# A change to a kernel

A Trainium2 kernel in raw Bass. Each change is traced through the code before it is run; then its result is given, and at the end why.

## The inputs

From the reference program:

~~~python
D_MODEL = 1024
BATCH = 1
SEQ = 256
DEPTH = 2
N_MIXERS = 2
N_MLA_LAYERS = (DEPTH + 1) // 2
N_DIL_LAYERS = DEPTH // 2
MLA_HEADS = 16
MLA_NOPE = 64
MLA_ROPE = 32
MLA_QK = MLA_NOPE + MLA_ROPE
MLA_V = 64
Q_LORA = 3 * D_MODEL // 8
KV_LORA = D_MODEL // 4
MLA_IN = Q_LORA + KV_LORA + MLA_ROPE
ROPE_THETA = 10000.0
Q_BLOCK = 128
DIL_GROUPS = ((128, 1), (512, 4), (2048, 16))
N_DIL_GROUPS = len(DIL_GROUPS)
DIL_HEADS = 16
DIL_HEAD_DIM = 64
DIL_IN = N_DIL_GROUPS * 3 * DIL_HEADS * DIL_HEAD_DIM
N_BUCKETS = 32
MAX_DISTANCE = 1024
D_FF = 4 * D_MODEL
N_MOD = 6
EPS = 1e-6
DEPTH_2 = 1
CHUNK = 64
MIX_WIDTH = D_MODEL
LRU_WIDTH = MIX_WIDTH // 2
LRU_BLOCKS = 8
LRU_BLOCK = LRU_WIDTH // LRU_BLOCKS
CONV_WIDTH = 4
LRU_C = 8.0
ATT_WIDTH = MIX_WIDTH - LRU_WIDTH
ATT_HEADS = 8
ATT_HEAD_DIM = ATT_WIDTH // ATT_HEADS
LEFT_CHUNKS = 8
BAND_CHUNKS = LEFT_CHUNKS + 1
REL_CLIP = 128
MEM_LEN = 256
MEM_HEADS = 4
MEM_HEAD_DIM = D_MODEL // MEM_HEADS
PEER_HEADS = 8
N_KEYS = 128
def setup_inputs(seed=0):
    out = dict(first_inputs(seed))
    for name, value in second_inputs(seed + 1).items():
        if name != "x":
            out[name + "_2"] = value
    return out
def setup_inputs(seed=0):
    import zlib
    import numpy as np
    out = dict(_drawn_inputs(seed))
    spreads = {}
    factors = {'norm_mix': 4.784,
     'mla_g_qa': 8.0,
     'mla_g_kva': 3.97,
     'mla_g_q': 8.0,
     'mla_g_k': 8.0,
     'dil_g_q': 8.0,
     'dil_g_k': 8.0,
     'rel_bias': 2.779,
     'conv_b_2': 2.688,
     'gate_a_b_2': 8.0,
     'gate_x_b_2': 8.0,
     'norm_grp_a_2': 3.547,
     'norm_grp_b_2': 3.643,
     'norm_cross_2': 8.0,
     'norm_mem_2': 8.0,
     'norm_ffn_2': 23.756,
     'norm_final_2': 7.937}
    for name, (base, spread) in spreads.items():
        noise = np.random.default_rng([zlib.crc32(name.encode()), seed]).standard_normal(out[name].shape)
        drawn = base * np.exp(spread * noise) if base else spread * noise
        out[name] = jnp.asarray(drawn.astype(out[name].dtype))
    for name, factor in factors.items():
        out[name] = (out[name] * factor).astype(out[name].dtype)
    return out
~~~

## The kernel

This version passes the check below. Parts that the changes do not touch are left out, as marked.

~~~python
from collections import deque
from contextlib import ExitStack
from itertools import chain
import numpy as np
import concourse.bass as bass
from concourse import mybir
ALU = mybir.AluOpType
ACT = mybir.ActivationFunctionType
F32 = mybir.dt.float32
I32 = mybir.dt.int32
U32 = mybir.dt.uint32
AX = mybir.AxisListType
# ... lines 13 to 32 left out
for _name, _n in [("ident", 128), ("ones", 128), ("blk", 128), ("invf", 16), ("lo", 1), ("eps", 1), ("iota", 128)]:
# ... lines 34 to 41 left out
class Engine:
    def __init__(self, e):
        self.e, self.known = e, {}
    def wait_ge(self, sem, value):
        if value > self.known.get(id(sem), 0):
            self.known[id(sem)] = value
            self.e.wait_ge(sem, value)
# ... lines 49 to 57 left out
def mix_order():
# ... lines 59 to 61 left out
    beside = {3: ("conv", 0), 4: ("conv", 1), 5: ("conv", 2), 6: ("conv", 3), 8: ("gates", 0), 9: ("lam", 0),
              10: ("decay", 0), 12: ("scan", 0)}
    steps = {20: 0, 21: 1, 22: 2, 23: 3, 24: 4, 25: 5, 26: 6, 27: 7, 28: 8, 29: 9}
    for i, (name, blk) in enumerate(units):
        out.append(("unit", name, blk))
        if i < 6:
            out.append(("memory", None, None))
        if i in beside:
            kind, c = beside[i]
            out.append((kind, None, c))
        if i == 14:
            out.append(("squares", "ya", None))
        if i == 15:
            out += [("sums", "ya", None), ("split", "ya", None)]
        if i in steps:
            out.append(("step", None, steps[i]))
# ... lines 78 to 81 left out
def cross_order():
    out = [("unit", "w_mem_v", 4), ("total", None, None)] + [("unit", "w_mem_v", i) for i in (5, 6, 7)]
    for i in range(8):
        out.append(("unit", "w_q_mem_2", i))
        if i in (2, 4, 6):
            out.append(("step", None, i // 2 - 1))
    out += [("step", None, 3), ("step", None, 4)]
    for i in range(8):
        out.append(("unit", "w_o_mem_2", i))
        if i in (1, 3):
            out.append(("step", None, 5 + i // 2))
    return out
# ... lines 94 to 132 stand in the diff
def plan():
    out = []
    def add(name, n, cols=1024, first=0):
        out.extend((name, first + i, cols) for i in range(n))
    add("mla_w_in", 4)
# ... lines 138 to 143 left out
    for kind, i, j in DIL_ORDER:
        if kind in ("dil_v", "dil_qk", "dil_w_o"):
# ... lines 146 to 148 left out
    for kind, name, blk in MIX_ORDER + CROSS_ORDER:
        if kind == "unit":
            add(name, 1, first=blk)
# ... lines 152 to 155 left out
PLAN = plan()
UNIT_OF = {(name, blk): u for u, (name, blk, _) in enumerate(PLAN)}
AHEAD = NSPLIT - 1
def buffers(nc, ctx):
    b = Bufs()
    count = [0]
    def sb(name, cols, dt=F32, where=ctx):
        count[0] += 1
        return where.enter_context(nc.sbuf_tensor(f"{name}_{count[0]}", [128, cols], dt))[:]
# ... lines 165 to 170 left out
    b.raw = [sb("raw", UNIT) for _ in range(NRAW)]
    b.wh = [sb("wh", UNIT, F32R) for _ in range(NSPLIT)]
    b.wl = [sb("wl", UNIT, F32R) for _ in range(NSPLIT)]
# ... lines 174 to 178 left out
    b.araw = [sb("araw", UNIT, where=lent) for _ in range(2)]
# ... lines 180 to 209 left out
    for layer in range(2):
# ... lines 211 to 213 left out
        m.sq = sb("mlp_sq", 2048, where=s)
# ... lines 215 to 219 left out
        b.mlp.append(m)
        s.close()
    m = b.dil = Bufs()
# ... lines 223 to 225 left out
    with ExitStack() as values:
        m.vtf = sb("vt", 8 * 768, where=values)
        m.vt = m.vtf.rearrange("p (c g t n) -> p c g t n", c=8, g=3, t=2)
    m.o = sb("dil_o", 8 * 768, F32R, s).rearrange("p (c x t) -> p c x t", c=8, x=3)
    m.B = sb("B", 2 * 16 * 512, where=s).rearrange("p (t h n) -> p t h n", t=2, h=16)
    m.work = sb("work", 2048, where=s)
    m.st = sb("dst", 64, where=s).rearrange("p (t s h) -> p t s h", t=2, s=2)
    with ExitStack() as early:
        m.step = sb("step", 1024, F32R, early).rearrange("p (g q) -> p g q", g=8)
        m.ot = sb("ot", 768, where=early)
# ... lines 236 to 243 stand in the diff
    m = b.mix = Bufs()
    m.memT = pair("memT", 2048, keep)
    m.memx = sb("memx", 2048, where=keep)
    m.mt = m.memx.rearrange("p (t n) -> p t n", t=2)
    m.kM = m.memx.rearrange("p (k t) -> p k t", k=8)
    m.vM = sb("vM", 2048, where=keep).rearrange("p (t n) -> p t n", t=2)
    s = ExitStack()
    m.sq = sb("mix_sq", 2048, where=s)
# ... lines 252 to 277 left out
    m.at = sb("at", 1024, where=s)
# ... lines 279 to 285 left out
    m.sq = sb("cross_sq", 2048, where=s)
# ... lines 287 to 297 left out
    tail = [m.C[:, (64 + 8 * z) * 256:] for z in range(8)]
    m.sq, m.skTf, m.tmp = tail[0][:, 0:2048], tail[1][:, 0:2048], tail[4][:, 0:768]
    m.skT = m.skTf.rearrange("p (z n) -> p z n", z=16)
    m.qP = tail[2][:, 0:4096].rearrange("p (z t) -> p z t", z=16)
    m.sc = tail[6][:, 0:4096].rearrange("p (t z n) -> p t z n", t=2, z=16)
# ... lines 303 to 337 left out
def tensor_program(e, b, S, at):
# ... lines 339 to 341 left out
    ident, ones, blk = cc(b, "ident"), cc(b, "ones"), cc(b, "blk")
# ... lines 343 to 348 left out
    def give(*name, sem, key):
        free.append((at[("bank",) + name], sem, key))
    def mm(o, l, r, start, stop, mark=None, loose=False):
        i = e.matmul(o, l, r, start=start, stop=stop, skip_group_check=loose)
        if mark:
            i.then_inc(S.pe, 1)
            n[0] += 1
            at[mark] = n[0]
# ... lines 357 to 362 left out
    def tr(o, i, mark=None):
# ... lines 364 to 392 left out
        ps = take(tag)
# ... lines 394 to 415 left out
    def norm_sums(tag, nk, sq):
        q3 = sq.rearrange("p (k t) -> p k t", k=nk)
        ps = take(tag, "sum")
# ... lines 419 to 421 left out
        give(tag, "sum", sem=S.act, key=(tag, "ms"))
    def square_sums(tag, c2, ring):
        if c2 == 0:
            take(tag, "total")
        ps = b.psum[:, at["bank", tag, "total"], :]
        pe.wait_ge(S.act, at[tag, "square", c2])
# ... lines 428 to 431 left out
        if c2 == 3:
            give(tag, "total", sem=S.act, key=(tag, "ms"))
# ... lines 434 to 437 left out
        project(tag, name, 1024, src, src_at, S.dve, after=after)
# ... lines 439 to 442 left out
        ps = b.psum[:, at["bank", tag, c // 2], :]
# ... lines 444 to 455 left out
        ps = b.psum[:, at["bank", tag, c2], :]
# ... lines 457 to 482 left out
    def attention_steps(tag, nh, scores, vals, dv, ptb, sbuf, out_sem):
# ... lines 484 to 488 left out
        def s2(h):
# ... lines 490 to 496 left out
            give(tag, "t", h, sem=S.act, key=(tag, "probT", h))
        def s3(h):
# ... lines 499 to 502 left out
            pe.wait_ge(S.act, at[tag, "probT", h])
# ... lines 504 to 521 left out
        step = attention_steps(tag, nh, *rest)
        for i in range(nh + 3):
            step(i)
    def mla():
# ... lines 526 to 555 left out
        def turned(key, x3, c0):
            ps = take(key + "T", c0)
            pe.wait_ge(S.pool, at["head", key, c0 // 8, "pool"])
            pe.wait_ge(S.dve, at["head", key, c0 // 8, "dve"])
# ... lines 560 to 596 left out
    def bias(t):
        m = b.dil
        tab = [x.rearrange("p (k e h) -> p k e h", k=4, e=3) for x in m.tabs]
        yield
        for gq in range(8):
            ps = take("bias", t, gq)
            for half in range(2):
                pe.wait_ge(S.dve, at["compare", t, gq, half])
                pe.wait_ge(S.dve, at["tabs"])
                for g in range(4):
                    c = (4 * half + g) * 64
                    for x in range(2):
                        mm(ps[:, c:c + 64], m.step[:, 4 * half + g, :], tab[x][:, :, 0, :], x == 0, x == 1,
                           mark=("bias", "all", t, gq, half) if g == 3 and x == 1 else None)
                if gq // 4 == t:
                    ps1 = take("bias", t, gq, half)
                    for g in range(4):
                        for x in range(2):
                            mm(ps1[:, g * 128:g * 128 + 128], m.step[:, 4 * half + g, :], tab[x][:, :, 1:3, :],
                               x == 0, x == 1, mark=("bias", "own", t, gq, half) if g == 3 and x == 1 else None)
                at["bias", "half", t, gq, half] = n[0]
            give("bias", t, gq, sem=S.dve, key=("bias", "out", t, gq))
            if gq // 4 == t:
                for half in range(2):
                    give("bias", t, gq, half, sem=S.dve, key=("bias", "own out", t, gq, half))
            yield
        yield
    def dilated():
        m = b.dil
        phase("dil")
        side = chain(bias(0), bias(1))
        wk = [m.work[:, i * 512:(i + 1) * 512] for i in range(4)]
        def values(blk, c2):
            g, h = blk // 8, blk % 2
# ... lines 631 to 633 left out
            j = weights("dil_v", blk)
# ... lines 635 to 637 left out
                    mm3(ps[:, t * 256:t * 256 + 256], sp(m.hh, 4 * h + k, 256, t * 128, 128),
                        wsp(j, k * 256, 256), h == 0 and t == 0 and k == 0, h == 1 and t == 1 and k == 3,
                        unit=t == 1 and k == 3, loose=True)
            if h:
                give("dv", g, c2, sem=S.act, key=("dv", "out", g, c2))
# ... lines 643 to 649 stand in the diff
            tile = slice(t * 128, t * 128 + 128)
            r0 = half * 64
            ps = take("ds", u)
            pe.wait_ge(S.dve, at["dqk", "out", c, 2])
            for g in range(3):
# ... lines 655 to 657 left out
                mm(o, q, k, True, True, mark=("dil", "scores", u) if g == 2 else None)
            give("ds", u, sem=S.dve, key=("dil", "biased", u))
        def s2(u):
            ps = take("dt", u)
            pe.wait_ge(S.dve, at["dil", "prob", u])
            for kb in range(4):
                tr(ps[:, kb * 128:kb * 128 + 128], wk[u % 3][:, kb * 128:kb * 128 + 128],
                   mark=("dil", "turned", u) if kb == 3 else None)
            give("dt", u, sem=S.act, key=("dil", "probT", u))
        def s3(u):
# ... lines 668 to 671 left out
            pe.wait_ge(S.act, at["dil", "probT", u])
            pe.wait_ge(S.act, at["dv", "out", 2, c // 2])
            r = half * 64
            for kb in range(4):
                v = m.vt[:, c, 0, kb, r:r + 64] if kb < 2 else m.vt[:, c, kb - 1, t, r:r + 64]
                mm(ps[r:r + 64, t * 128:t * 128 + 128], v, wk[3][:, kb * 128:kb * 128 + 128], kb == 0, kb == 3,
                   mark=("dil", "pv", u) if kb == 3 else None)
            if u % 4 == 3:
                give("do", c, sem=S.dve, key=("dil", "out", c))
# ... lines 681 to 687 left out
        def rows(i):
# ... lines 689 to 691 left out
            j = weights("dil_w_o", i)
            pe.wait_ge(S.dve, at["dil", "out", i])
            for c in range(8):
# ... lines 695 to 697 left out
                mm(o, w[0], x[:, 0, :], first, False, loose=True)
                mm(o, w[0], x[:, 1, :], False, False, loose=True)
                if c == 7:
                    e.matmul(o, w[1], x[:, 0, :], start=False, stop=last, skip_group_check=True).then_inc(S.unit, 1)
                else:
                    mm(o, w[1], x[:, 0, :], False, last, loose=True,
                       mark=("dil_o", "done", c // 2) if last else None)
        for kind, i, z in DIL_ORDER:
            if kind == "dil_v":
                values(i, z)
                next(side, None)
            elif kind == "biased":
                for _ in side:
# ... lines 711 to 721 left out
            elif kind == "scale":
                give("dqk", i, z, sem=S.dve, key=("dqk", "out", i, z))
# ... lines 724 to 760 left out
        step = attention_steps("chunk", 8, scores, lambda h, kb: m.v2[:, kb, h * 64:h * 64 + 64], 64, work[:, 1],
                               work[:, 0], S.act)
        side = memory()
        squares = {"ya": m.xcf, "yb": m.work[:, 0:1024]}
        for kind, name, i in MIX_ORDER:
# ... lines 766 to 785 left out
    def cross():
# ... lines 787 to 797 left out
        def values(h, kb):
# ... lines 799 to 801 left out
        step = attention_steps("mem", 4, scores, values, 256, work[:, 1], work[:, 0], S.dve)
        for kind, name, i in CROSS_ORDER:
# ... lines 804 to 870 left out
def scalar_program(e, b, S, at, d):
    ac = Engine(e)
    n = [0]
    nhi = [0]
    eps = cc(b, "eps")
    def act(o, i, f, mark=None, **kw):
        e.activation(o, i, f, **kw).then_inc(S.act, 1)
        n[0] += 1
        if mark:
            at[mark] = n[0]
        return n[0]
    def ahead(u):
        while nhi[0] <= min(u + AHEAD, len(PLAN) - 1):
# ... lines 884 to 886 left out
            e.activation(b.wh[v % NSPLIT][:, 0:cols], b.raw[v % NRAW][:, 0:cols], ACT.Copy).then_inc(S.hi, 1)
# ... lines 888 to 892 left out
    def bank(*name):
        return b.psum[:, at[("bank",) + name], :]
# ... lines 895 to 900 left out
        act(x, src, ACT.Identity, scale=scale, bias=eps, mark=(tag, "ms"))
        ac.wait_ge(S.act, n[0])
        act(y, x, ACT.Abs_reciprocal_sqrt, mark=(tag, "rs0"))
# ... lines 904 to 907 left out
    def norm_tail(tag, nk, tmp):
        ac.wait_ge(S.pe, at[tag, "sum"])
# ... lines 910 to 915 left out
    def square(tag, c2, ring, after):
# ... lines 917 to 923 left out
    def norm_x(tag, sums, shift, dst, sq, tmp, beside=None):
# ... lines 925 to 946 left out
    def attention_steps(tag, nh, scale, biased, sbuf, ptb, st, per, out):
        def step(i):
            if i < nh:
                src = sbuf[:, i % 3, :] if biased else bank(tag, "s", i)
                ac.wait_ge(S.dve, at[tag, "negmax", i])
                for t in range(2):
                    act(sbuf[:, i % 3, t * 256:t * 256 + 256], src[:, t * 256:t * 256 + 256], ACT.Exp,
                        bias=st[:, 1, i, t:t + 1], scale=scale, accum_out=st[:, 2, i, t:t + 1],
                        mark=(tag, "exp", i))
            if 0 <= i - 2 < nh:
                h = i - 2
                ac.wait_ge(S.pe, at[tag, "turned", h])
# ... lines 959 to 962 left out
    def mla():
# ... lines 964 to 968 left out
        act(b.cond, b.cond, ACT.Silu, mark=("cond",))
# ... lines 970 to 996 left out
        for c0 in (0, 2, 4):
            ac.wait_ge(S.pe, at["latT", "turned", c0])
# ... lines 999 to 1004 left out
        act(m.trig, m.trig, ACT.Sin, mark=("trig",))
        for s in range(6):
            u = unit("mla_w_qb", s)
            ac.wait_ge(S.unit, u + 1)
            act(m.q_tok[:, :, s * 256:s * 256 + 256], bank("qb", s).rearrange("p (t n) -> p t n", t=2), ACT.Copy,
                mark=("qb", "out", s))
        for s in range(4):
            u = unit("mla_w_kvb", s)
            for t in range(2):
# ... lines 1014 to 1018 left out
                act(m.k_tok[:, t, 4 * s:4 * s + 4, 0:64], p3[:, :, 0:64], ACT.Copy, mark=("kvb", "k", s, t))
            if s == 1:
                ac.wait_ge(S.dve, at["q rope"])
                act(m.sqh, m.q_tok.rearrange("p t n -> p (t n)"), ACT.Square, mark=("head", "square", "q"))
        ac.wait_ge(S.dve, at["k rope"])
        ac.wait_ge(S.act, n[0])
        act(m.kTf[:, 0:3072], m.k_flat, ACT.Square, mark=("head", "square", "k"))
        for x, key in enumerate("qk"):
            h = [m.hs[:, 128 * x + 32 * z:128 * x + 32 * z + 32] for z in range(4)]
            ac.wait_ge(S.dve, at["head", "sum", key])
            rsqrt(("head", key), h[0], 1.0 / 96, h[1], h[3])
        def turned(c0):
            ac.wait_ge(S.pe, at["qT", "turned", c0])
            act(m.qT[0:96, c0:c0 + 2, :], bank("qT", c0)[0:96].rearrange("p (c t) -> p c t", c=2), ACT.Copy,
                scale=vc(b, "g_q", 0)[0:96, :], mark=("qT", "out", c0))
        turned(0)
        turned(2)
        work = m.work.rearrange("p (z b n) -> p z b n", z=2, b=3)
        step = attention_steps("mla", 16, 96.0 ** -0.5, False, work[:, 0], work[:, 1], m.st, 4,
                               lambda c2, mark: split_out("mla", c2, m.hh, mark))
        for i in range(19):
            if i % 2 == 0 and i + 4 < 16:
                turned(i + 4)
            step(i)
        residual("mla_o", "mla_w_o", m.sqh)
    def mlp(layer, norm, sums):
        m, tag = b.mlp[layer], f"mlp{layer}"
        phase(tag)
        _, shift = shift_gain(b, layer, 3)
        norm_x(norm, sums, shift, m.hh, m.sq, m.tmp)
        for c in range(32):
            u = unit("mlp_w1", 32 * layer + c)
            if c % 2:
# ... lines 1052 to 1058 left out
                act(m.h1[0][:, c2 * 512:c2 * 512 + 512], r, ACT.Square, mark=((tag, 1), "hi", c2))
        for s in range(32):
            unit("mlp_w2", 32 * layer + s)
        for c2 in range(4):
            square((tag, 2), c2, m.rbf, ((tag, 2), "out", c2))
    def dilated():
        m = b.dil
        phase("dil")
        _, shift = shift_gain(b, 1, 0)
        norm_x("n2", ("mlp0", 2), shift, m.hh, m.work[:, 0:2048], m.vtf[:, 0:768])
        ac.wait_ge(S.dve, at["tab diff"])
# ... lines 1070 to 1085 stand in the diff
                act(m.o[:, c, 0, :], bank("do", c)[:, 0:256], ACT.Copy, mark=("dil", "o hi", c))
        for kind, i, z in DIL_ORDER:
            if kind == "dil_v":
                u = unit("dil_v", i)
                if i % 2:
# ... lines 1091 to 1093 left out
                    act(m.vt[:, 2 * z:2 * z + 2, g, :, :],
                        bank("dv", g, z).rearrange("p (t c n) -> p c t n", t=2, c=2), ACT.Copy, mark=("dv", "out", g, z))
            elif kind == "biased":
                ac.wait_ge(S.dve, at["bias", "out", 1, 7])
                ac.wait_ge(S.dve, at["bias", "own out", 1, 7, 1])
            elif kind in ("dil_qk", "dil_w_o"):
# ... lines 1100 to 1123 stand in the diff
            square("dil_o", c2, m.work, ("dil_o", "out", c2))
    def mixer2():
        m = b.mix
        phase("mix")
        norm_x("n4", ("mlp1", 2), None, m.hh, m.sq, m.tmp)
        def memory():
            ac.wait_ge(S.c_mem, 16)
            for t in range(2):
                ac.wait_ge(S.act, n[0])
                act(m.iaf, m.mt[:, t, :], ACT.Square, scale=1.0 / 32, accum_out=m.sm[:, t:t + 1])
# ... lines 1134 to 1137 left out
            for c in range(0, 8, 2):
                ac.wait_ge(S.pe, at[("memT", c), "turned", 0])
                for k in range(2):
                    act(m.memT[0][:, (c + k) * 256:(c + k) * 256 + 256],
                        bank(("memT", c), 0)[:, k * 256:k * 256 + 256], ACT.Copy, scale=vc(b, "memn", c + k),
                        mark=(("memT", c), "hi"))
                yield
        def out(c2, u):
# ... lines 1146 to 1148 left out
            if kind == "x":
                act(m.xp[:, c:c + 2, 3:259], p3, ACT.Copy, mark=tag)
            elif kind == "g":
                act(m.ge[:, c:c + 2, :], p3, ACT.Gelu_apprx_tanh, mark=tag)
            else:
                dst = m.q2 if kind == "q" else m.k2
                act(dst[:, c:c + 2, :], p3, ACT.Copy, scale=0.125 if kind == "q" else 1.0, mark=tag)
        def attended(c2, mark):
            ac.wait_ge(S.pe, at[mark])
            act(m.at[:, c2 * 512:c2 * 512 + 512], bank("chunk", "o", c2), ACT.Copy, mark=("chunk", "out", c2))
        work = m.work.rearrange("p (z b n) -> p z b n", z=2, b=3)
        step = attention_steps("chunk", 8, 1.0, True, work[:, 0], work[:, 1], m.st, 4, attended)
        side = memory()
        src = {"ya": m.Laf, "yb": m.at}
        sq = {"ya": m.xcf, "yb": m.work[:, 0:1024]}
        for kind, name, i in MIX_ORDER:
            if kind == "unit":
# ... lines 1166 to 1168 left out
                elif i % 2 and name == "w_in_2v":
                    ac.wait_ge(S.unit, u + 1)
                    act(m.v2[:, :, i // 2 * 256:i // 2 * 256 + 256],
                        bank("v2", i // 2).rearrange("p (t n) -> p t n", t=2), ACT.Copy, mark=("v2", "out", i // 2))
                elif i % 2 and name == "w_mem_k":
                    ac.wait_ge(S.unit, u + 1)
                    act(m.kM[:, i - 1:i + 1, :], bank("mk", i // 2).rearrange("p (c t) -> p c t", c=2), ACT.Copy,
# ... lines 1176 to 1219 left out
        step = attention_steps("mem", 4, 1.0 / 16, False, work[:, 0], work[:, 1], m.st, 1,
                               lambda c2, mark: split_out("mem", c2, x.memT, mark))
        for kind, name, i in CROSS_ORDER:
# ... lines 1223 to 1236 left out
    def peer():
# ... lines 1238 to 1261 left out
        act(gd, gd, ACT.Exp, mark=("gate exp",))
        near = 0
        for q in range(64):
            o1 = m.one[q % 4][:, 0]
            for i in range(4):
                t = 4 * q + i
                if i == 1 or (i == 3 and q % 4):
# ... lines 1269 to 1274 left out
                    if q >= 4:
                        ac.wait_ge(S.pe, at["one", "mm", q - 4])
                    near_last[near] = act(o1[:, i, :], m.dist[near], ACT.Relu, scale=m.minus[1][:, t:t + 1],
                                          bias=m.selT[:, 2, t:t + 1], mark=("one", "act", q))
# ... lines 1279 to 1291 left out
        ac.wait_ge(S.dve, at["final sum"])
# ... lines 1293 to 1307 left out
def vector_program(e, b, S, at):
# ... lines 1309 to 1311 left out
    def op(i, mark=None):
# ... lines 1313 to 1319 left out
    def tt(o, x, y, f, mark=None):
# ... lines 1321 to 1325 left out
    def stt(o, x, s, y, f0, f1, mark=None):
        return op(e.scalar_tensor_tensor(out=o, in0=x, scalar=s, in1=y, op0=f0, op1=f1), mark)
    def ttr(o, x, y, f0, f1, init, acc, mark=None):
        return op(e.tensor_tensor_reduce(out=o, in0=x, in1=y, scale=1.0, scalar=init, op0=f0, op1=f1, accum_out=acc),
                  mark)
    def cp(o, x, mark=None):
        return op(e.tensor_copy(o, x), mark)
    def red(o, x, f, mark=None):
        return op(e.tensor_reduce(o, x, AX.X, f), mark)
    def recip(o, x, mark=None):
# ... lines 1336 to 1347 left out
    def bank(*name):
        return b.psum[:, at[("bank",) + name], :]
# ... lines 1350 to 1373 left out
    def tick(every=1):
        ticks[0] += 1
        if ticks[0] % every == 0:
            next(mods, None)
# ... lines 1378 to 1380 left out
    def rsqrt(tag, x, y, o):
        ve.wait_ge(S.act, at[tag, "rs0"])
# ... lines 1383 to 1410 left out
    def norm_x(tag, gain, shift, dst, sq, tmp, beside=None):
# ... lines 1412 to 1466 left out
    def attention_steps(tag, nh, scale, bias, sbuf, st, per, out):
        def step(i):
            if i < nh:
# ... lines 1470 to 1473 left out
                else:
                    if i >= 3:
                        ve.wait_ge(S.pe, at[tag, "turned", i - 3])
# ... lines 1477 to 1493 left out
    def mla():
# ... lines 1495 to 1509 left out
        ve.wait_ge(S.act, at["early", "sum", 12])
# ... lines 1511 to 1559 left out
        def rope(d1, d2, x1, x2, cs, sn, shape, sizes, w, mark=None):
# ... lines 1561 to 1589 left out
        for key in "qk":
            ve.wait_ge(S.act, at["head", "square", key])
# ... lines 1592 to 1603 left out
        def turned(c0):
            ve.wait_ge(S.pe, at["kT", "turned", c0])
# ... lines 1606 to 1611 left out
        step = attention_steps("mla", 16, 96.0 ** -0.5, None, work[:, 0], m.st, 4,
                               lambda c2: split_out("mla", c2, m.hh))
# ... lines 1614 to 1654 left out
    def bias(t):
        m = b.dil
        def compare(gq):
            for half in range(2):
# ... lines 1659 to 1661 left out
                if gq or t:
                    ve.wait_ge(S.pe, at["bias", "half", t if gq else 0, (gq - 1) % 8, half])
                stt(m.step[:, 4 * half:4 * half + 4, :], pq, cc(b, "lo"), pk, ALU.add, ALU.is_le,
                    mark=("compare", t, gq, half))
        def evac(gq):
# ... lines 1667 to 1669 left out
            ve.wait_ge(S.pe, at["bias", "all", t, gq, 1])
            tt(B[:, :, gq * 32:gq * 32 + 32], bank("bias", t, gq).rearrange("p (c h) -> p h c", h=16), mk, ALU.add,
               mark=("bias", "out", t, gq))
            if gq // 4 == t:
                for half in range(2):
                    ve.wait_ge(S.pe, at["bias", "own", t, gq, half])
                    ps = bank("bias", t, gq, half).rearrange("p (c e h) -> p e h c", e=2, h=16)
                    for x in range(2):
                        cq = 256 + 128 * x + (gq % 4) * 32 + 16 * half
                        mk = mask[:, cq:cq + 16].unsqueeze(1).broadcast_to([128, 16, 16])
                        tt(B[:, :, cq:cq + 16], ps[:, x, :, :], mk, ALU.add, mark=("bias", "own out", t, gq, half))
# ... lines 1681 to 1691 left out
    def dilated():
        m = b.dil
        phase("dil")
        wk = [m.work[:, i * 512:(i + 1) * 512] for i in range(4)]
# ... lines 1696 to 1704 left out
        ve.wait_ge(S.pos_rows, 16)
        ts(pI[:, 320:321], pI[:, 320:321], -1, None, ALU.bitwise_xor)
        own()
        tt(pI[:, 0:320], pI[:, 0:320], pI[:, 320:321].broadcast_to([128, 320]), ALU.add)
        own()
# ... lines 1710 to 1716 stand in the diff
            stt(sq, sq, 1.5, y, ALU.add, ALU.mult)
            own()
            if c >= 2:
                ve.wait_ge(S.pe, at["dil", "scores", 4 * (c - 2) + 3])
            ps = bank("dqk", c, g)
            for x, gain in enumerate(("dil_g_q", "dil_g_k")):
                z = slice(256 * x, 256 * x + 256)
                stt(m.qk[:, c % 2, 2 * g + x, :], ps[:, z], vc(b, gain, g), sq[:, z], ALU.mult, ALU.mult,
                    mark=("dqk", "out", c, g))
        def step(i):
            if i < 32:
                c, t, h = i // 4, i // 2 % 2, 2 * (i // 4) + i % 2
                if i >= 3:
                    ve.wait_ge(S.pe, at["dil", "turned", i - 3])
                ve.wait_ge(S.pe, at["dil", "scores", i])
                ttr(wk[i % 3], bank("ds", i), m.B[:, t, h, :], ALU.add, ALU.max, -3e38, m.st[:, t, 0, h:h + 1],
                    mark=("dil", "biased", i))
                own()
                ts(m.st[:, t, 0, h:h + 1], m.st[:, t, 0, h:h + 1], -1.0, None, ALU.mult, mark=("dil", "negmax", i))
            if 0 <= i - 1 < 32:
# ... lines 1737 to 1739 left out
                ve.wait_ge(S.act, at["dil", "exp", u])
                recip(r, r)
                own()
                ts(wk[u % 3], wk[u % 3], r, None, ALU.mult, mark=("dil", "prob", u))
            if 0 <= i - 3 and (i - 3) % 4 == 3:
                c = (i - 3) // 4
                ve.wait_ge(S.act, at["dil", "o hi", c])
                tt(m.o[:, c, 1, :], bank("do", c)[:, 0:256], m.o[:, c, 0, :].bitcast(F32), ALU.subtract,
                   mark=("dil", "out", c))
        for kind, i, z in DIL_ORDER:
            if kind in ("dil_v", "dil_qk", "dil_w_o"):
# ... lines 1751 to 1762 stand in the diff
                step(i)
        mod_until(80)
        own()
        for c in range(8):
            if c < 6:
# ... lines 1768 to 1830 left out
        step = attention_steps("chunk", 8, 1.0, m.B2, work[:, 0], m.st, 4, None)
        side = memory()
        for kind, name, i in MIX_ORDER:
# ... lines 1834 to 1875 left out
        step = attention_steps("mem", 4, 1.0 / 16, None, work[:, 0], m.st, 1, lambda c2: split_out("mem", c2, x.memT))
        for kind, name, i in CROSS_ORDER:
# ... lines 1878 to 1926 left out
    def peer():
# ... lines 1928 to 1951 left out
        for s, k in ((0, 2), (2, 1)):
            ve.wait_ge(S.pe, at["sel", "turned", s])
# ... lines 1954 to 1958 left out
        def times(q):
            v = m.C3[:, :, 4 * q:4 * q + 4]
            ve.wait_ge(S.pe, at["one", "mm", q])
# ... lines 1962 to 1964 left out
        for q in range(64):
            o1, o2 = m.one[q % 4][:, 0], m.one[q % 4][:, 1]
            if q >= 4:
                ve.wait_ge(S.pe, at["one", "mm", q - 4])
# ... lines 1969 to 1987 left out
        ve.wait_ge(S.act, at["final square",])
# ... lines 1989 to 2005 left out
def pool_program(e, b, S, at, d):
# ... lines 2007 to 2011 left out
        at[mark] = n[0]
# ... lines 2013 to 2032 left out
    def tick(count, every=1):
        for _ in range(count):
            ticks[0] += 1
            if ticks[0] % every == 0:
                next(mods, None)
# ... lines 2038 to 2045 left out
    def mla():
# ... lines 2047 to 2052 left out
        po.wait_ge(S.act, at["early", "sum", 12])
        po.wait_ge(S.dve, at["early done"])
        tick(6)
        e.dma_start(m.posI, d["pos_col"]).then_inc(S.pos_col, 16)
        tick(6)
        tick(4)
        for x, key in enumerate("qk"):
            po.wait_ge(S.dve, at["head", "rs", key])
            x4 = m.q_tok.rearrange("p t (h n) -> p t h n", h=16) if key == "q" else m.k_tok
            h3 = m.hs[:, 128 * x + 64:128 * x + 96].rearrange("p (t h) -> p t h", t=2).unsqueeze(3)
            for half in range(2):
                z = slice(8 * half + 6, 8 * half + 8)
                tt(x4[:, :, z, :], x4[:, :, z, :], h3[:, :, z].broadcast_to([128, 2, 2, 96]), ALU.mult,
                   ("head", key, half, "pool"))
        tick(19)
    def dilated():
        m = b.dil
        phase("dil")
# ... lines 2071 to 2078 stand in the diff
        phase("mix")
        e.dma_start(m.mt, d["mem"]).then_inc(S.c_mem, 16)
        lows("n4", m)
        e.dma_start(m.gwf, d["gates"]).then_inc(S.gates, 16)
        e.dma_start(m.B2f, d["rb"]).then_inc(S.rb, 16)
    def peer():
# ... lines 2085 to 2090 left out
        for q in range(64):
            o1, o2 = m.one[q % 4][:, 0], m.one[q % 4][:, 1]
            t2, t3 = 4 * q + 2, 4 * q + 3
            if q >= 4:
                po.wait_ge(S.pe, at["one", "mm", q - 4])
# ... lines 2096 to 2104 left out
    tick(64, 2)
    dilated()
    phase("mlp1")
    tick(64, 4)
    for _ in mods:
# ... lines 2110 to 2114 left out
def sync_program(e, b, S, at, d, out):
    sy = Engine(e)
    def weights(u):
        name, blk, cols = PLAN[u]
        if u >= NRAW:
            sy.wait_ge(S.lo, u - NRAW + 1)
        e.dma_start(b.raw[u % NRAW][:, 0:cols], d[name][blk][:, 0:cols]).then_inc(S.raw[u % NRAW], 16)
# ... lines 2122 to 2134 left out
    S = Sems()
    def sem(name):
        return ctx.enter_context(nc.semaphore("s_" + name))
    S.pe, S.act, S.dve, S.pool = sem("pe"), sem("act"), sem("dve"), sem("pool")
    S.hi, S.lo, S.unit = sem("hi"), sem("lo"), sem("unit")
    S.raw = [sem(f"raw{i}") for i in range(NRAW)]
    S.early = [sem(f"early{i}") for i in range(8)]
    S.ada = [sem(f"ada{i}") for i in range(2)]
    S.c_con, S.c_vec, S.c_x, S.c_cond, S.c_mem = sem("con"), sem("vec"), sem("x"), sem("cond"), sem("mem")
    S.pos_col, S.pos_rows, S.tables, S.mask = sem("pos_col"), sem("pos_rows"), sem("tables"), sem("mask")
    S.rb, S.gates, S.skT, S.norm_final, S.out = (sem("rb"), sem("gates"), sem("skT"), sem("norm_final"), sem("out"))
    return S
def program(nc, d, out):
    ctx = ExitStack()
    b, S, at = buffers(nc, ctx), semaphores(nc, ctx), Marks()
# ... lines 2150 to 2154 left out
    at.counting = False
    blockc = ctx.enter_context(nc.Block())
    @blockc.sync
    def _(e):
        sync_program(e, b, S, at, d, out)
    @blockc.scalar
    def _(e):
        scalar_program(e, b, S, at, d)
    @blockc.vector
    def _(e):
        vector_program(e, b, S, at)
    @blockc.gpsimd
    def _(e):
        pool_program(e, b, S, at, d)
    @blockc.tensor
    def _(e):
# ... lines 2171 to 2176 left out
        at, n = CON[name]
# ... lines 2178 to 2218 left out
def lay_out(i):
# ... lines 2220 to 2254 left out
        at, n = VEC[name]
# ... lines 2256 to 2278 left out
    seq, _ = bucket_order()
# ... lines 2280 to 2315 left out
~~~

## The check

Each version is built for the chip and then run in the instruction-level simulator with its race detector on. The run must end, and the outputs must be finite and agree with the reference within bounds. A version can fail by a data race, a semaphore race, a deadlock, NaN or inf, wrong values, a read of memory that it has not written, or a refusal by the build. The simulator fills memory that was never written with NaN and refuses most reads of bytes that still belong to an earlier tile.

## Change 1, to the kernel above

~~~diff
--- before.py
+++ after.py
@@ -94,39 +94,48 @@
 MIX_ORDER, CROSS_ORDER = mix_order(), cross_order()
 def dil_order():
     values = [("dil_v", 8 * g + x, x // 2) for g in range(3) for x in range(8)]
-    out = [e for e in values if e[2] < 3] + [("biased", 0, 0)]
-    summed = []
-    def after_unit():
-        if summed:
-            c, g = summed.pop(0)
-            out.append(("sum", c, g))
-            if g:
-                out.append(("mean", c, g))
+    out = []
+    for i, e in enumerate([e for e in values if e[2] < 3]):
+        out.append(e)
+        if i % 4 == 3:
+            out.append(("tick", 0, 0))
+    out.append(("biased", 0, 0))
+    late = [e for e in values if e[2] == 3]
+    def beside(c, z):
+        if z % 2 == 0:
+            s, g = (c, z // 2 - 1) if z else (c - 1, 2)
+            if 0 <= s < 8:
+                out.append(("sum", s, g))
+        s, g = {3: (c, 0), 5: (c, 1), 0: (c - 1, 2)}.get(z, (-1, 0))
+        if c and z == 3:
+            out.append(("root", c - 1, 0))
+        if c and z in (3, 4):
+            out.append(("root square", c - 1, z - 3))
+        if c and z == 4:
+            out.append(("root square", c - 1, 2))
+        if 0 <= s < 8:
+            out.append(("mean", s, g))
+        if z % 2 and c < 8:
+            out.append(("square", c, z // 2))
+        if z in (0, 2, 3):
+            out.append(("tick", c, z))
+        if c and z in (3, 4):
+            out.append(("scale", c - 1, z - 3))
+        if c and z == 4:
+            out.append(("scale", c - 1, 2))
+        for u in {0: (4 * c - 8, 4 * c - 7), 1: (4 * c - 6, 4 * c - 5)}.get(z, ()):
+            if 0 <= u < 24:
+                out.append(("step", u, 0))
     for c in range(8):
-        steps = {4: 4 * c - 4, 5: 4 * c - 3, 0: 4 * c - 6, 1: 4 * c - 5}
         for z in range(6):
             out.append(("dil_qk", 8 * z + c, z))
-            after_unit()
-            if z == 3:
-                out.append(("mean", c, 0))
-            if z % 2:
-                out.append(("square", c, z // 2))
-                summed.append((c, z // 2))
-            if steps.get(z, -1) >= 0:
-                out.append(("step", steps[z], 0))
-            if c and z == 1:
-                out.append(("root", c - 1, 0))
-            if c and z == 2:
-                out += [("root square", c - 1, 0), ("scale", c - 1, 0), ("scale", c - 1, 1)]
-            if c and z == 3:
-                out.append(("scale", c - 1, 2))
-    late = [e for e in values if e[2] == 3]
-    out.append(late[0])
-    after_unit()
-    out += [late[1], ("step", 26, 0), ("root", 7, 0), late[2], ("root square", 7, 0), ("scale", 7, 0), late[3],
-            ("scale", 7, 1), ("scale", 7, 2), late[4], late[5]]
-    for e in ((27,), 0, (28,), 1, (29,), 2, (30,), 3, 4, (31,), 5, (32,), (33,), (34,), 6, 7):
-        out.append(("step", e[0], 0) if isinstance(e, tuple) else ("dil_w_o", e, 0))
+            beside(c, z)
+    for z in range(6):
+        out.append(late[z])
+        beside(8, z)
+    tail = [(24,), (25, 26), (27, 28), (29, 30), (31, 32), (33, 34), (), ()]
+    for i, steps in enumerate(tail):
+        out += [("step", u, 0) for u in steps] + [("dil_w_o", i, 0)]
     return out
 DIL_ORDER = dil_order()
 PLAN = []
@@ -236,8 +245,10 @@
         m.maskc = sb("maskc", 1024, where=early)
         m.tabs = pair("tabs", 192, early)
         m.pF = sb("pF", 320, where=early)
-    m.hw = sb("head_work", 6 * 512, where=s).rearrange("p (x g n) -> p x g n", x=2, g=3)
-    m.hsq = sb("head_squares", 4 * 512, where=s).rearrange("p (g n) -> p g n", g=4)
+    m.hms = sb("head_means", 4 * 512, where=s).rearrange("p (g n) -> p g n", g=4)
+    m.hrs = sb("head_roots", 3 * 512, where=s).rearrange("p (g n) -> p g n", g=3)
+    sq = [sb("head_squares", 512, where=s) for _ in range(3)]
+    m.hsq, m.hrq = [sq[0], sq[2], sq[2]], [sq[1], sq[0], sq[1]]
     s.close()
     lent.close()
     keep = ExitStack()
@@ -643,7 +654,7 @@
         def head_sums(c, g):
             ps = take("headsum", c, g)
             pe.wait_ge(S.act, at["head square", c, g])
-            mm(ps, blk, m.hsq[:, (3 * c + g) % 4, :], True, True, mark=("headsum", c, g))
+            mm(ps, blk, m.hsq[g], True, True, mark=("headsum", c, g))
             give("headsum", c, g, sem=S.act, key=("headsum", "ms", c, g))
         def s1(u):
             c, t, half = u // 4, u // 2 % 2, u % 2
@@ -1070,16 +1081,16 @@
         act(m.tabs[0], m.ot[:, 0:192], ACT.Copy, mark=("tabs", "hi"))
         wk = [m.work[:, i * 512:(i + 1) * 512] for i in range(4)]
         def step(i):
+            if 0 <= i - 2 < 32:
+                if i >= 3:
+                    ac.wait_ge(S.pe, at["dil", "pv", i - 3])
+                ac.wait_ge(S.pe, at["dil", "turned", i - 2])
+                act(wk[3], bank("dt", i - 2), ACT.Copy, mark=("dil", "probT", i - 2))
             if i < 32:
                 c, t, h = i // 4, i // 2 % 2, 2 * (i // 4) + i % 2
                 ac.wait_ge(S.dve, at["dil", "negmax", i])
                 act(wk[i % 3], wk[i % 3], ACT.Exp, bias=m.st[:, t, 0, h:h + 1], accum_out=m.st[:, t, 1, h:h + 1],
                     mark=("dil", "exp", i))
-            if 0 <= i - 2 < 32:
-                if i >= 3:
-                    ac.wait_ge(S.pe, at["dil", "pv", i - 3])
-                ac.wait_ge(S.pe, at["dil", "turned", i - 2])
-                act(wk[3], bank("dt", i - 2), ACT.Copy, mark=("dil", "probT", i - 2))
             if 0 <= i - 3 and (i - 3) % 4 == 3:
                 c = (i - 3) // 4
                 ac.wait_ge(S.pe, at["dil", "pv", i - 3])
@@ -1100,24 +1111,35 @@
                 u = unit(kind, i)
             elif kind == "square":
                 ac.wait_ge(S.unit, u + 1)
+                if z == 0 and i >= 2:
+                    ac.wait_ge(S.dve, at["dqk", "out", i - 2, 1])
+                if z == 1 and i >= 1:
+                    ac.wait_ge(S.pe, at["headsum", i - 1, 2])
+                if z == 2:
+                    ac.wait_ge(S.pe, at["headsum", i, 1])
+                act(m.hsq[z], bank("dqk", i, z), ACT.Square, mark=("head square", i, z))
+            elif kind == "mean":
                 past = 3 * i + z - 4
                 if past >= 0:
                     ac.wait_ge(S.dve, at["dqk", "out", past // 3, past % 3])
-                act(m.hsq[:, (past + 4) % 4, :], bank("dqk", i, z), ACT.Square, mark=("head square", i, z))
-            elif kind == "mean":
-                if i:
-                    ac.wait_ge(S.dve, at["dqk", "out", i - 1, z])
                 ac.wait_ge(S.pe, at["headsum", i, z])
-                act(m.hw[:, 0, z, :], bank("headsum", i, z), ACT.Identity, scale=1.0 / 64, bias=eps,
+                act(m.hms[:, (past + 4) % 4, :], bank("headsum", i, z), ACT.Identity, scale=1.0 / 64, bias=eps,
                     mark=("headsum", "ms", i, z))
             elif kind == "root":
                 ac.wait_ge(S.act, n[0])
+                if i:
+                    ac.wait_ge(S.dve, at["dqk", "out", i - 1, 2])
                 for g in range(3):
-                    act(m.hw[:, 1, g, :], m.hw[:, 0, g, :], ACT.Abs_reciprocal_sqrt, mark=("root", i, g))
+                    act(m.hrs[:, g, :], m.hms[:, (3 * i + g) % 4, :], ACT.Abs_reciprocal_sqrt, mark=("root", i, g))
             elif kind == "root square":
-                for g in range(3):
-                    ac.wait_ge(S.act, at["root", i, g])
-                    act(m.hsq[:, (3 * i + g) % 4, :], m.hw[:, 1, g, :], ACT.Square, mark=("head rs0", i, g))
+                ac.wait_ge(S.act, at["root", i, z])
+                if z == 0 and i:
+                    ac.wait_ge(S.dve, at["dqk", "out", i - 1, 2])
+                if z == 1 and i < 7:
+                    ac.wait_ge(S.pe, at["headsum", i + 1, 0])
+                if z == 2:
+                    ac.wait_ge(S.dve, at["dqk", "out", i, 0])
+                act(m.hrq[z], m.hrs[:, z, :], ACT.Square, mark=("head rs0", i, z))
             elif kind == "step":
                 step(i)
         for c2 in range(4):
@@ -1710,7 +1732,7 @@
         cp(m.pF, pI[:, 0:320])
         side = chain(bias(0), bias(1))
         def head_norm(c, g):
-            sq, ms, y = m.hsq[:, (3 * c + g) % 4, :], m.hw[:, 0, g, :], m.hw[:, 1, g, :]
+            sq, ms, y = m.hrq[g], m.hms[:, (3 * c + g) % 4, :], m.hrs[:, g, :]
             ve.wait_ge(S.act, at["head rs0", c, g])
             stt(sq, ms, -0.5, sq, ALU.mult, ALU.mult)
             own()
@@ -1751,12 +1773,11 @@
                 u = unit(kind, i)
                 if kind == "dil_v":
                     next(side, None)
-                    tick(4)
-                elif kind == "dil_qk":
-                    tick(2)
             elif kind == "biased":
                 for _ in side:
                     pass
+            elif kind == "tick":
+                tick()
             elif kind == "scale":
                 head_norm(i, z)
             elif kind == "step":
@@ -2071,8 +2092,7 @@
         e.dma_start(m.maskc, d["mask"]).then_inc(S.mask, 16)
         e.dma_start(m.ot[:, 0:384], d["tables"]).then_inc(S.tables, 16)
         e.dma_start(m.ot[:, 384:705].bitcast(I32), d["pos_rows"]).then_inc(S.pos_rows, 16)
-        tick(24, 4)
-        tick(48, 2)
+        tick(sum(kind == "tick" for kind, i, z in DIL_ORDER))
         mod_until(80)
     def mixer2():
         m = b.mix
~~~

### Trace

1. Hunks in order.
- `dil_order` is rewritten. It emits new "tick" entries, sums on even z, means at z = 3, 5 and the next 0, root and root squares at z = 3, 4, and steps two at a time at z = 0, 1. It has a new tail.
- `m.hw`/`m.hsq` become `hms` (4 slots), `hrs` (3 slots) and three squares buffers sq0 to sq2.
- `head_sums` reads `m.hsq[g]`.
- In the ACT `step`, probT now stands before exp.
- The ACT square, mean, root and root square branches get new slots and waits.
- `head_norm` reads the new names.
- DVE ticks move to "tick" entries, and the Pool tick count becomes their sum.

2. Space. Old: 6·512 + 4·512 = 5120 words. New: 2048 + 1536 + 3·512 = 5120 words. The total is unchanged. The block lies over `early` (step 1024, ot 768, maskc 1024, tabs 384, pF 320 = 3520 words). Only `hms` and most of `hrs` touch that. ACT's "biased" branch waits on `("bias", "out", 1, 7)` and `("bias", "own out", 1, 7, 1)`, the end of every reader. Closed.

3. The order for round c.
- z0: sum(c-1,2), mean(c-1,2), tick, steps 4c-8 and 4c-7.
- z1: square(c,0), steps 4c-6 and 4c-5.
- z2: sum(c,0), tick.
- z3: root(c-1), root square(c-1,0), mean(c,0), square(c,1), tick, scale(c-1,0).
- z4: sum(c,1), root squares (c-1,1) and (c-1,2), scales (c-1,1) and (c-1,2).
- z5: mean(c,1), square(c,2).

Rounds 2 to 7 give steps 0..23 and the tail gives 24..34, each once. Round 8 finishes sum, mean, root and scale of head pair 7. Sets are complete: 24 sums, 24 means, 24 squares, 24 scales.

4. sq0 = `hsq[0]`, `hrq[1]`.
- square(c,0) overwrites what DVE used for (c-2,1). The line `if z == 0 and i >= 2` waits for that out. At c=1 the earlier reader is headsum(0,0), already awaited by mean(0,0).
- root square(i,1) overwrites square(i+1,0), read by headsum(i+1,0), and that is waited for i<7.
- At i=7 there is no wait of its own. The last use is by DVE for (6,1), and root(7) waited for `("dqk","out",6,2)`, later on the same in-order queue. Closed there.

5. sq1 = `hrq[0]`, `hrq[2]`. root square(i,0) waits out(i-1,2), and root square(i,2) waits out(i,0). The latter needs DVE's scale(i,0) at z3, which needs only rs0(i,0), issued earlier on ACT. There is no cycle.

sq2 = `hsq[1]`, `hsq[2]`. square(c,1) waits headsum(c-1,2), whose sum is at z0. square(c,2) waits headsum(c,1), whose sum is at z4, before z5. Both waits are reachable.

6. `hms`, slot (3i+z)%4. The previous holder is 3i+z-4.
- mean(c,0) waits (c-2,2), scaled in round c-1.
- mean(c,1) waits (c-1,0), scaled at z3, before z5.
- mean(c,2), in round c+1, waits (c-1,1), scaled at z4 of round c.
- First trip: past = -4, slot 0; DVE reads (0)%4 = 0. Last: 3·7+2 = 23, slot 3, past 19 = (6,1), slot 3.

Root reads follow a wait for all of `n[0]`, which is ACT's own completion count, so the read after write is covered. `hrs` is rewritten only after out(i-1,2), which itself implies that all three rs0 reads ended. Each root square waits for its own root.

7. Could scores read an unwritten or overwritten `qk`? Step 4c-8 stands at c,z0. Its `dqk out (c-2,2)` was emitted at c-1,z4. DVE's overwrite for (c-1) needs scores 4(c-3)+3 = 4c-9, and steps to 4c-5 precede it. For pair 7, scores 23 are needed and step 23 has been issued. Fine.

8. PSUM banks, FIFO `free`, eight banks.
- At c,z4: dqk(c-1,1), (c-1,2), (c,0), (c,1), (c,2) and do are held, six. Headsum(c,1) takes the bank of headsum(c,0), whose release is mean(c,0) at z3. It is reachable.
- Next z0: dqk(c+1,0) takes the bank of dqk(c-1,0), already scaled. Headsum(c,2) takes headsum(c,1)'s, released by mean(c,1) at z5.
- Steps: dqk(c-1) three, dqk(c,0), do, so three are free. ds and dt alternate: for the last two of a round's four steps, ds(i+2) takes dt(i-2), if s2 serves i-2 in step i (its index is in left-out lines). That release is ACT's probT(i-2) in step i.
- Tail: w_o's four plus do leave three again.

No take waits on something emitted later.

9. The ACT step reorder. probT(i-2) waits pv(i-3) and turned(i-2), then exp(i). Does PE need exp(i) for those? Turned(i-2) needs prob(i-2), from DVE step i-1, which waits exp(i-2). Pv(i-3) needs probT(i-3), ACT step i-1. Neither needs exp(i), so no cycle. `wk[3]` is still guarded by pv(i-3), and `wk[i % 3]` by DVE's turned(i-3) wait. Two steps back to back on DVE write their new scores to different thirds, with those same waits.

10. `m.o` shares the bytes of `vt`, 768 words per c. o(c) is written after pv of 4c+3. Late values write c = 6, 7, and all six come before step 24. Pv 24 runs in step 27 and waits `dv out 2, 3`. dil_w_o i needs out i at step 4i+6: w_o 6 needs 30, w_o 7 needs 34, both already issued. w_o 5 needs 26. Closed.

11. Ticks. The early 18 values give 4, rounds 0..7 give 24, round 8 gives 3, so 31. DVE calls `tick()` 31 times and Pool calls `tick(31)`, every=1 on both. Before, Pool gave 6 + 24 = 30. Both then run `mod_until(80)`. The counter phase changes for `tick(64, 4)`, yet any 64 consecutive counts contain 16 multiples. Pool's issue of the modulation loads is left out. The pace is nearly the old one (three per six units, four in the first eighteen), so a stall there has no printed support.

12. Do the other programs tolerate "tick"? ACT's printed chain tests kinds explicitly and ignores it. The PE dispatch is partly left out, though kinds such as "root" must already fall through it. Operand legality: square and mean read PSUM on ACT into SBUF fp32, as before. `blk` against an fp32 `m.hsq[g]` keeps shape 128×512, one bank.

13. Weighing. No race, cycle or changed arithmetic was found. The riskiest new access is root square(7,1) writing sq0 without a wait of its own, closed by root's `ac.wait_ge(S.dve, at["dqk", "out", i - 1, 2])`. The remaining doubt is in left-out lines, chiefly the pacing of the modulation loads. The forecast is a pass.

Verdict before the run: it passes the check (chance of passing: 84 in 100).

### Result

The version passed the check.

## Why change 1 passed

A near version was refused by the build:

~~~text
AssertionError: ran out of SBUF while allocating tensor head_squares_75 (dt.float32[128, 2560]); need 10240B, have 4128B (base=225216, top=229344)
  line 2319, in kernel: program(nc, views(t), out)
  line 2155, in program: b, S, at = buffers(nc, ctx), semaphores(nc, ctx), Marks()
  line 247, in buffers: m.hsq = sb("head_squares", 5 * 512, where=s).rearrange("p (g n) -> p g n", g=5)
  line 170, in sb: return where.enter_context(nc.sbuf_tensor(f"{name}_{count[0]}", [128, cols], dt))[:]
~~~

From that version to this one (the hunks that bear on the fault; 3 others are left out):

~~~diff
--- before.py
+++ after.py
@@ -107,20 +107,24 @@
             if 0 <= s < 8:
                 out.append(("sum", s, g))
-        s, g = {3: (c, 0), 5: (c, 1), 1: (c - 1, 2)}.get(z, (-1, 0))
+        s, g = {3: (c, 0), 5: (c, 1), 0: (c - 1, 2)}.get(z, (-1, 0))
         if c and z == 3:
-            out.append(("root square", c - 1, 0))
+            out.append(("root", c - 1, 0))
+        if c and z in (3, 4):
+            out.append(("root square", c - 1, z - 3))
+        if c and z == 4:
+            out.append(("root square", c - 1, 2))
         if 0 <= s < 8:
             out.append(("mean", s, g))
         if z % 2 and c < 8:
             out.append(("square", c, z // 2))
-        if c and z >= 3:
+        if z in (0, 2, 3):
+            out.append(("tick", c, z))
+        if c and z in (3, 4):
             out.append(("scale", c - 1, z - 3))
-        for u in {5: (4 * c - 4,), 0: (4 * c - 7,), 1: (4 * c - 6, 4 * c - 5)}.get(z, ()):
-            if u >= 0:
+        if c and z == 4:
+            out.append(("scale", c - 1, 2))
+        for u in {0: (4 * c - 8, 4 * c - 7), 1: (4 * c - 6, 4 * c - 5)}.get(z, ()):
+            if 0 <= u < 24:
                 out.append(("step", u, 0))
-        if c and z == 2:
-            out.append(("root", c - 1, 0))
-        if z in (0, 1, 5):
-            out.append(("tick", c, z))
     for c in range(8):
         for z in range(6):
@@ -243,7 +246,8 @@
         m.tabs = pair("tabs", 192, early)
         m.pF = sb("pF", 320, where=early)
-    m.hms = sb("head_means", 5 * 512, where=s).rearrange("p (g n) -> p g n", g=5)
+    m.hms = sb("head_means", 4 * 512, where=s).rearrange("p (g n) -> p g n", g=4)
     m.hrs = sb("head_roots", 3 * 512, where=s).rearrange("p (g n) -> p g n", g=3)
-    m.hsq = sb("head_squares", 5 * 512, where=s).rearrange("p (g n) -> p g n", g=5)
+    sq = [sb("head_squares", 512, where=s) for _ in range(3)]
+    m.hsq, m.hrq = [sq[0], sq[2], sq[2]], [sq[1], sq[0], sq[1]]
     s.close()
     lent.close()
@@ -651,5 +655,5 @@
             ps = take("headsum", c, g)
             pe.wait_ge(S.act, at["head square", c, g])
-            mm(ps, blk, m.hsq[:, (3 * c + g) % 5, :], True, True, mark=("headsum", c, g))
+            mm(ps, blk, m.hsq[g], True, True, mark=("headsum", c, g))
             give("headsum", c, g, sem=S.act, key=("headsum", "ms", c, g))
         def s1(u):
@@ -1108,23 +1112,33 @@
             elif kind == "square":
                 ac.wait_ge(S.unit, u + 1)
-                past = 3 * i + z - 5
-                if past >= 0:
-                    ac.wait_ge(S.dve, at["dqk", "out", past // 3, past % 3])
-                act(m.hsq[:, (past + 5) % 5, :], bank("dqk", i, z), ACT.Square, mark=("head square", i, z))
+                if z == 0 and i >= 2:
+                    ac.wait_ge(S.dve, at["dqk", "out", i - 2, 1])
+                if z == 1 and i >= 1:
+                    ac.wait_ge(S.pe, at["headsum", i - 1, 2])
+                if z == 2:
+                    ac.wait_ge(S.pe, at["headsum", i, 1])
+                act(m.hsq[z], bank("dqk", i, z), ACT.Square, mark=("head square", i, z))
             elif kind == "mean":
-                past = 3 * i + z - 5
+                past = 3 * i + z - 4
                 if past >= 0:
                     ac.wait_ge(S.dve, at["dqk", "out", past // 3, past % 3])
                 ac.wait_ge(S.pe, at["headsum", i, z])
-                act(m.hms[:, (past + 5) % 5, :], bank("headsum", i, z), ACT.Identity, scale=1.0 / 64, bias=eps,
+                act(m.hms[:, (past + 4) % 4, :], bank("headsum", i, z), ACT.Identity, scale=1.0 / 64, bias=eps,
                     mark=("headsum", "ms", i, z))
             elif kind == "root":
                 ac.wait_ge(S.act, n[0])
+                if i:
+                    ac.wait_ge(S.dve, at["dqk", "out", i - 1, 2])
                 for g in range(3):
-                    act(m.hrs[:, g, :], m.hms[:, (3 * i + g) % 5, :], ACT.Abs_reciprocal_sqrt, mark=("root", i, g))
+                    act(m.hrs[:, g, :], m.hms[:, (3 * i + g) % 4, :], ACT.Abs_reciprocal_sqrt, mark=("root", i, g))
             elif kind == "root square":
-                for g in range(3):
-                    ac.wait_ge(S.act, at["root", i, g])
-                    act(m.hsq[:, (3 * i + g) % 5, :], m.hrs[:, g, :], ACT.Square, mark=("head rs0", i, g))
+                ac.wait_ge(S.act, at["root", i, z])
+                if z == 0 and i:
+                    ac.wait_ge(S.dve, at["dqk", "out", i - 1, 2])
+                if z == 1 and i < 7:
+                    ac.wait_ge(S.pe, at["headsum", i + 1, 0])
+                if z == 2:
+                    ac.wait_ge(S.dve, at["dqk", "out", i, 0])
+                act(m.hrq[z], m.hrs[:, z, :], ACT.Square, mark=("head rs0", i, z))
             elif kind == "step":
                 step(i)
@@ -1719,5 +1733,5 @@
         side = chain(bias(0), bias(1))
         def head_norm(c, g):
-            sq, ms, y = m.hsq[:, (3 * c + g) % 5, :], m.hms[:, (3 * c + g) % 5, :], m.hrs[:, g, :]
+            sq, ms, y = m.hrq[g], m.hms[:, (3 * c + g) % 4, :], m.hrs[:, g, :]
             ve.wait_ge(S.act, at["head rs0", c, g])
             stt(sq, ms, -0.5, sq, ALU.mult, ALU.mult)
~~~

Space is where this could most easily break. The change keeps `hms` at 4 blocks, `hrs` at 3 and the squares at `for _ in range(3)`. That is ten blocks of 512 fp32, 20480 bytes per partition, the same as the old 6 + 4.

The near version asked for 5 + 3 + 5, which is 26624 bytes. Its message gives base=225216 after eight blocks (16384 bytes), so the region began at 208832. Ten blocks end at 229312, 32 bytes below top=229344. Its thirteen blocks are three too many; this version drops the fifth `hms` block and two of the five squares blocks. The deciding rule, that an allocation must fit below top, comes from the message.

Three squares buffers serve both `m.hsq` and `m.hrq`, so reuse must be ordered:
- sq0: the wait on `at["dqk", "out", i - 2, 1]` before square z = 0, and on `at["headsum", i + 1, 0]` before root square z = 1.
- sq1: `at["dqk", "out", i - 1, 2]` and `at["dqk", "out", i, 0]`.
- sq2: `at["headsum", i - 1, 2]` and `at["headsum", i, 1]`.

The four `hms` slots rest on `past = 3 * i + z - 4`. Each awaited scale or sum stands earlier in `dil_order`, so no wait closes a cycle. What removing one of these waits would do is not run.

On a chip. No chip run of this version is shown, and a pass in the simulator leaves that open.

The trace in hindsight. The forecast was right. Step 2 decided the space question: 5120 words before and after. Steps 4 to 6 decided the reuse of the squares and of `hms`. Recounted, one phrase is too strong: step 5 says that scale(i,0) needs only rs0(i,0), while `head_norm` also waits for `at["dil", "scores", 4 * (c - 2) + 3]` from c = 2 on. Step 7 covers that wait, so the conclusion stands. Step 2 left the margin unstated; by the near message it is 32 bytes. Step 8 leans on the left-out `take` and step index, step 11 on the left-out modulation loads, and step 12 on the partly left-out PE dispatch. The pass settles those three doubts for the simulator only.

To carry over. When a rewrite splits scratch into more buffers near the SBUF limit, add the blocks in bytes. Then, for each buffer shared by two roles, match every overwrite to a wait on its last reader and check that this reader is issued earlier in the new order.
